# A change to a kernel

A Trainium2 kernel in raw Bass. Each change is traced through the code before it is run; then its result is given, and at the end why.

## The inputs

From the reference program:

~~~python
D_MODEL = 1024
BATCH = 1
SEQ = 512
DEPTH = 2
CHUNK = 64
N_MIXERS = 2
HEAD_SIZE = 64
N_HEADS = D_MODEL // HEAD_SIZE
D_FF = 4 * D_MODEL
CONV_WIDTH = 3
D_DECAY_LORA = 64
D_AAA_LORA = 64
D_MV_LORA = 32
D_GATE_LORA = 160
N_CONV_LAYERS = (DEPTH + 1) // 2
N_RWKV_LAYERS = DEPTH // 2
N_VRES = max(N_RWKV_LAYERS - 1, 0)
N_MOD = 6
NORM_EPS = 1e-6
GN_EPS = 64e-5
DEPTH_2 = 1
N_MEM = 256
RET_HEADS = 4
RET_DV = D_MODEL // 2 // RET_HEADS
RET_DK = RET_DV // 2
RET_QK_W = RET_HEADS * RET_DK
RET_V_W = RET_HEADS * RET_DV
DIFF_HEADS = 4
DIFF_DH = D_MODEL // 2 // DIFF_HEADS // 2
DIFF_DV = 2 * DIFF_DH
DIFF_QK_W = DIFF_HEADS * 2 * DIFF_DH
DIFF_V_W = DIFF_HEADS * DIFF_DV
MIX_W = RET_V_W + DIFF_V_W
IN_COLS = 2 * RET_QK_W + 2 * RET_V_W + 2 * DIFF_QK_W + DIFF_V_W
XATTN_HEADS = 4
XATTN_DH = D_MODEL // XATTN_HEADS
D_FF_2 = ((8 * D_MODEL // 3 + 127) // 128) * 128
RET_CHUNK = 128
Q_BLOCK = 128
ROPE_BASE = 10000.0
EPS = 1e-6
_drawn_inputs = setup_inputs
def setup_inputs(seed=0):
    out = dict(first_inputs(seed))
    for name, value in second_inputs(seed + 1).items():
        if name != "x":
            out[name + "_2"] = value
    return out
def setup_inputs(seed=0):
    import zlib
    import numpy as np
    out = dict(_drawn_inputs(seed))
    spreads = {}
    factors = {'rw_w1': 8.0,
     'rw_w2': 8.0,
     'rw_a0': 6.881,
     'rw_a1': 6.792,
     'rw_a2': 6.791,
     'rw_k_k': 2.892,
     'rw_ln_w': 6.559,
     'rw_ln_b': 8.0,
     'ffn1_norm_2': 6.202,
     'mix_norm_2': 3.218,
     'ret_out_norm_2': 8.0,
     'diff_lq1_2': 4.721,
     'diff_lk1_2': 8.0,
     'diff_out_norm_2': 25.355,
     'xattn_norm_2': 8.0,
     'mem_norm_2': 8.0,
     'ffn2_norm_2': 21.338,
     'final_norm_2': 8.016}
    for name, (base, spread) in spreads.items():
        noise = np.random.default_rng([zlib.crc32(name.encode()), seed]).standard_normal(out[name].shape)
        drawn = base * np.exp(spread * noise) if base else spread * noise
        out[name] = __import__('jax').numpy.asarray(drawn.astype(out[name].dtype))
    for name, factor in factors.items():
        out[name] = (out[name] * factor).astype(out[name].dtype)
    return out
~~~

## The kernel

This version passes the check below. Parts that the changes do not touch are left out, as marked.

~~~python
from contextlib import ExitStack
import math
from concourse import mybir
F32 = mybir.dt.float32
F32R = mybir.dt.float32r
U32 = mybir.dt.uint32
ALU = mybir.AluOpType
ACT = mybir.ActivationFunctionType
AX = mybir.AxisListType.X
MUL, ADD, SUB, MAXO = ALU.mult, ALU.add, ALU.subtract, ALU.max
VECS = ["g00", "g01", "g10", "g11", "final_g", "cw0", "cw1", "cw2",
        "mu0", "mu1", "mu2", "mu3", "mu4", "mu5", "w0", "a0", "k_k", "k_a", "r_k", "ln_w", "ln_b",
        "ffn1_norm", "mix_norm", "xattn_norm", "mem_norm", "ffn2_norm", "final_norm",
        "ret_norm", "diff_norm"]
VOFF = {n: 8 * i for i, n in enumerate(VECS)}
NRAW = 4
NSPLIT = 3
# ... lines 18 to 30 left out
DEPTH_K = {n: kc for n, _, _, kc in PROJ}
# ... lines 32 to 40 left out
WANT = pieces()
FIRST = {}
LAST = {}
for _u, _p in enumerate(WANT):
    FIRST.setdefault(_p[0], _u)
    LAST[_p[0]] = _u
HALT = FIRST["gw2"]
WHOLE = [u for n in ("da1", "ga1", "da2", "gb1") for u in range(FIRST[n], LAST[n] + 1)]
SPLIT = [u for u in range(len(WANT)) if u not in WHOLE]
SLOT = {u: (i - SPLIT.index(HALT)) % NSPLIT for i, u in enumerate(SPLIT)}
EARLIER = {u: SPLIT[i - NSPLIT] for i, u in enumerate(SPLIT) if i >= NSPLIT and not HALT <= u < HALT + NSPLIT}
POOLED = range(FIRST["w_in"] + 8, LAST["w_in"] + 1)
def steps(name):
    for u in range(FIRST[name], LAST[name] + 1):
        _, kind, a, k0, n = WANT[u]
        if kind == "m":
            mms = [(a, k0 + i, i) for i in range(n)]
            ended = [a] if k0 + n == DEPTH_K[name] else []
        else:
# ... lines 60 to 65 stand in the diff
        self.value = {}
        self.counted = False
        self.count = dict.fromkeys(sems, 0)
    def again(self):
        self.counted = True
        self.count = dict.fromkeys(self.sems, 0)
    def up(self, sem, *events, by=1):
        self.count[sem] += by
        for e in events:
            self.value[e] = (self.sems[sem], self.count[sem])
        return self.sems[sem], by
    def at(self, *event):
        return self.value[event] if self.counted else (None, 0)
class Waits:
# ... lines 80 to 82 left out
    def wait_ge(self, sem, value):
        if self.eng is not None and self.passed.get(sem.name, 0) < value:
            self.passed[sem.name] = value
            self.eng.wait_ge(sem, value)
class Counted:
    def then_inc(self, sem, by):
        return self
# ... lines 90 to 94 left out
class Banks:
# ... lines 96 to 100 left out
        self.before = {}
        self.held = set()
    def take(self, key, hold=False):
# ... lines 104 to 109 left out
        earlier, self.before[b], self.place[key] = self.before.get(b), key, b
        return b, earlier
    def take_two(self, key, hold=False):
# ... lines 113 to 116 left out
        earlier = [self.before[i] for i in (b, b + 1) if i in self.before]
        self.before[b] = self.before[b + 1] = key
        self.place[key] = b
# ... lines 120 to 122 left out
    def release(self, key, n=1):
        for i in range(n):
            self.held.discard(self.place[key] + i)
# ... lines 126 to 131 left out
def key_order():
    at = [[] for _ in range(25)]
    for f in range(8):
        at[f].append(("mix", 40 + f))
    for f, i in enumerate([1, 2, 4, 5, 7, 8, 9, 10]):
# ... lines 137 to 188 left out
SUMS = {"ret": HEADS[0:4], "diff": HEADS[4:7], "last": HEADS[7:8]}
SUMS_OF = {x: b for b, xs in SUMS.items() for x in xs}
FIRST_COL = {"ret": 0, "diff": 16, "last": 28}
# ... lines 192 to 194 left out
    at = [[] for _ in range(30)]
# ... lines 196 to 223 left out
    at[18] = [("out", 0), ("out", 1)] + at[18] + [("out", 2)] + [("spread", "diff", hh) for hh in range(3)]
# ... lines 225 to 238 left out
    at = [[] for _ in range(20)]
# ... lines 240 to 258 left out
def build(nc, D, out):
    ctx = ExitStack()
    with ctx:
# ... lines 262 to 269 left out
        S = Signals({n: ctx.enter_context(nc.semaphore("s_" + n)) for n in names})
        B = Banks()
        ps = ctx.enter_context(nc.psum_tensor("ps", [128, 8, 512], F32))
        X = sb("X", [128, 8, 512])
# ... lines 274 to 278 left out
        ones = sb("ones", [128, 128])
# ... lines 280 to 295 left out
        RG = SQ + 8192
        WK = RG + 40960
# ... lines 298 to 300 left out
        sqt = [sqa[:, 0], sqa[:, 1]]
        acc, rstd = sqa[:, 2], sqa[:, 3]
        raw_ = at_("raw", RG, [128, NRAW, 1024])
        WHs = at_("WHs", RG + 16384, [128, NSPLIT, 1024], F32R)
        WLs = at_("WLs", RG + 16384 + 4096 * NSPLIT, [128, NSPLIT, 1024], F32R)
        HH = at_("HH", WK, [128, 8, 512], F32R)
        HL = at_("HL", WK + 16384, [128, 8, 512], F32R)
# ... lines 308 to 317 left out
        ML = [at_("M%df" % i, WK + 32800 + 32768 * i, [128, 8, 512]) for i in range(2)]
        MW = {n: at_("M" + n, WK + o, [128, 8, 512]) for n, o in (("d", 49184), ("a", 65568), ("g", 81952))}
# ... lines 320 to 363 left out
        XF = X[:, :, :].rearrange("p f t -> p (f t)")
# ... lines 365 to 370 left out
        mA, mR, m1 = [over(msk[:, 64 * i:64 * i + 64], 4) for i in (0, 1, 3)]
# ... lines 372 to 395 left out
        h = lambda k: (HH[:, k], HL[:, k])
# ... lines 397 to 409 left out
        def taken(*key):
            return ps[:, B.place[key]]
        def taken_two(*key):
            return ps[:, B.place[key]:B.place[key] + 2]
        def odd(x, n):
            return x.rearrange("p (n two b) -> p n two b", two=2, b=n)[:, :, 1]
        def pe_program(pe, on):
            def bank(*key, hold=False):
                b, earlier = B.take(key, hold)
                if earlier is not None:
                    on.wait_ge(*S.at("free", *earlier))
                return ps[:, b]
            def bank_two(*key, hold=False):
                b, earlier = B.take_two(key, hold)
                for x in earlier:
                    on.wait_ge(*S.at("free", *x))
                return ps[:, b:b + 2]
# ... lines 427 to 459 stand in the diff
                        if events:
# ... lines 461 to 466 stand in the diff
                        after(u - FIRST[name])
            def turn(o, x, events, sem, cols=4):
                for j in range(cols):
                    t = pe.transpose(o[:, 128 * j:128 * j + 128], x(j), ident[:, :])
                t.then_inc(*S.up(sem, *events))
            on.wait_ge(*S.at("tables"))
            norm("a")
            dense("cw_in", h, lambda k: ("HL", "a", k))
            dense("cw_out", hm, lambda k: ("zlo", k))
            for layer in (0,):
                norm("m0")
                dense("mw1_0a", h, lambda k: ("HL", "m0", k))
                dense("mw2_0a", hm, lambda k: ("mlo", "mw1_0a", k))
                dense("mw1_0b", h, lambda k: ("HL", "m0", k))
                dense("mw2_0b", hm, lambda k: ("mlo", "mw1_0b", k))
# ... lines 482 to 485 left out
            def gates(name):
                w, o = raw(FIRST[name]), bank(name, 0)
                for k in range(8):
                    on.wait_ge(*S.at("xlo", 24 + k))
                    t = pe.matmul(o, w[:, 128 * k:128 * k + 128], MW["g"][:, k], start=k == 0, stop=k == 7)
                t.then_inc(*S.up("mm_dense", ("full", name, 0), ("used", FIRST[name])))
            dense("wv", xm(0), lambda k: ("xlo", k))
            w, o = raw(FIRST["da1"]), bank("da1", 0)
            for k in range(8):
                for p, x in enumerate("da"):
                    on.wait_ge(*S.at("xlo", 8 + 8 * p + k))
                    t = pe.matmul(o[half(p)], w[:, 128 * k + 64 * p:128 * k + 64 * p + 64], MW[x][:, k], start=k == 0, stop=k == 7)
            t.then_inc(*S.up("mm_dense", ("full", "da1", 0), ("used", FIRST["da1"])))
            gates("ga1")
            w = raw(FIRST["da2"])
            on.wait_ge(*S.at("inner", 0))
            on.wait_ge(*S.at("inner", 1))
            for m in range(8):
                for p, name in enumerate(("dw2", "aw2")):
                    o = bank(name, m)
                    t = pe.matmul(o, w[half(p), 128 * m:128 * m + 128], T64[half(p)], start=True, stop=True)
                    t.then_inc(*S.up("mm_dense", ("full", name, m), ("used", FIRST["da2"])))
            gates("gb1")
            def keys(i):
                for what, f in KEYS[i]:
                    if what == "sums":
                        o = bank("sums", f)
# ... lines 513 to 518 left out
                    if what == "spread":
                        o = bank("unit", f)
# ... lines 521 to 527 left out
            dense("wk", xm(0), lambda k: ("xlo", 32 + k), after=keys)
            dense("wr", xm(1), lambda k: ("xlo", 40 + k), after=lambda i: keys(i + 12))
            def ready(c, f):
                on.wait_ge(*S.at("l", f))
                on.wait_ge(*S.at("a2", f))
                on.wait_ge(*S.at("K2", f))
                on.wait_ge(*S.at("R", f))
# ... lines 535 to 698 left out
            def gate_out(m):
# ... lines 700 to 703 left out
                for k in range(2):
                    on.wait_ge(*S.at("lo", u + k))
# ... lines 706 to 710 left out
                t.then_inc(*S.up("mm_dense", ("full", "gw2", m), ("used", u), ("used", u + 1)))
            for x in SCAN:
# ... lines 713 to 725 left out
                if x[0] == "bonus" and x[2] == 1:
# ... lines 727 to 729 left out
                    pe.matmul(o, bones[:, :], sqt[f % 2], start=True, stop=True).then_inc(*S.up("mm_scan", ("full", "bonus", f)))
# ... lines 731 to 749 left out
            def norms_within(i):
                if i == 0:
# ... lines 752 to 756 left out
                    t.then_inc(*S.up("mm_norm", ("full", "norm", "fg2")))
# ... lines 758 to 764 left out
            def attend(what, *x):
# ... lines 766 to 821 left out
                if what == "sum":
# ... lines 823 to 827 left out
                    for c in range(4):
                        col = 4 * SUMS[batch].index(x) + c
# ... lines 830 to 833 left out
                if what == "spread":
                    batch = SUMS_OF[x]
                    col = FIRST_COL[batch] + 4 * SUMS[batch].index(x)
# ... lines 837 to 842 left out
                if what == "msum":
                    o = bank("norm", "mem")
                    on.wait_ge(*S.at("acc", "mem", 7))
                    for c in range(2):
                        t = pe.matmul(o[:, c:c + 1], acc[:, 128 * c:128 * c + 128], ones[:, 0:1], start=True, stop=True)
                    t.then_inc(*S.up("mm_norm", ("full", "norm", "mem")))
                if what == "mspread":
                    o = bank("rb", "mem", hold=True)
                    on.wait_ge(*S.at("rec", "mem"))
# ... lines 852 to 854 left out
                    t.then_inc(*S.up("mm_norm", ("full", "rb", "mem")))
                if what == "mend":
                    B.release(("rb", "mem"))
            def attend_in(first):
                def mid(i, place, places):
                    if i >= first and i - first + (18 if first == 0 else 0) < len(ATTENTION):
                        row = ATTENTION[i - first + (18 if first == 0 else 0)]
                        for j, x in enumerate(row):
                            if (j + 1) * places // (len(row) + 1) == place:
                                attend(*x)
# ... lines 865 to 872 left out
            def recall(what, n):
# ... lines 874 to 885 left out
                if what == "turn":
                    o = bank("xt", n)
                    on.wait_ge(*S.at("xshared", n))
                    turn(o, lambda j: EBx[:, n % 4, 128 * j:128 * j + 128], [("full", "xt", n)], "mm_attn", 2)
                if what == "read":
                    for e in range(2):
                        o = bank("xo", n, e)
# ... lines 893 to 900 left out
            def recall_in(first):
                def mid(i, place, places):
                    row = MEMORY[first + i]
                    for j, x in enumerate(row):
                        if (j + 1) * places // (len(row) + 1) == place:
                            recall(*x)
                return mid
            dense("wkv", lambda k: (MNs[:, 0, k], MNs[:, 1, k]), lambda k: ("mnlo", k), n=256, after=norm_beside)
            dense("wq", h, lambda k: ("HL", "xa", k), mid=recall_in(0))
            dense("wo", lambda k: (OX[0][:, k], OX[1][:, k]), lambda k: ("oxlo", k), mid=recall_in(8))
            ffn(2, "f2")
            norm("end")
        def act_program(act, on):
            weights = [0]
            warmed = [0]
            def ahead(u, limit):
                while weights[0] < min(u + AHEAD + 1, limit):
                    v = weights[0]
                    weights[0] += 1
                    if v in WHOLE:
                        continue
                    n = 128 * WANT[v][4]
                    on.wait_ge(*S.at("raw", v))
                    if v in EARLIER:
                        on.wait_ge(*S.at("used", EARLIER[v]))
# ... lines 926 to 932 left out
                    act.activation(WHs[:, SLOT[v], 0:n], raw_[:, v % NRAW, 0:n], ACT.Copy).then_inc(*S.up("w_hi", ("hi", v)))
# ... lines 934 to 938 left out
                    on.wait_ge(*S.at("warm", i - 1))
                act.activation(st[:, 7:8], eps6[:, 0:1], func).then_inc(*S.up("a_warm", ("warm", i)))
            def dense(name, evac=None, after=None):
                limit = HALT if FIRST[name] < HALT else len(WANT)
                for u, _, ended in steps(name):
                    ahead(u, limit)
                    if after:
                        after(u - FIRST[name])
                    for m in ended:
                        if evac:
                            evac(m)
            def root(tag):
                on.wait_ge(*S.at("full", "norm", tag))
                on.wait_ge(*S.at("eps"))
# ... lines 953 to 960 stand in the diff
            def norm_within(tag):
                def after(i):
                    if i == 0:
                        root(tag)
                    if i == 2:
                        spread(tag)
                return after
            def square(tag, f, src, n=512):
                if f >= 2:
                    on.wait_ge(*S.at("acc", tag, f - 2))
                act.activation(sqt[f % 2][:, 0:n], src, ACT.Square).then_inc(*S.up("a_norm", ("sq", tag, f)))
            def residual(name):
                def evac(m):
# ... lines 974 to 978 left out
                    on.wait_ge(*S.at("X", to, m))
                    square(tag, m, X[:, m])
                    if name in GAINS:
                        act.activation(HH[:, m], X[:, m], ACT.Identity,
                                       scale=gains(name)[:, m:m + 1]).then_inc(*S.up("a_in", ("HH", tag, m)))
                    if name == "mw2_1b":
                        if m:
                            on.wait_ge(*S.at("acc2", m - 1))
                        act.activation(r1, X[:, m], ACT.Square, scale=vc("final_g", m)).then_inc(*S.up("a_norm", ("sq2", m)))
                return evac
            def shifted(tag, layer, j, f):
                on.wait_ge(*S.at("t", tag, f))
                act.activation(HH[:, f], sqt[f % 2], ACT.Identity, bias=md(layer, j, f)).then_inc(*S.up("a_in", ("HH", tag, f)))
            on.wait_ge(*S.at("cb"))
            act.activation(sqt[0], cbc[:, 0:512], ACT.Sigmoid).then_inc(*S.up("a_norm", ("csig", 0)))
            act.activation(sqt[1], cbc[:, 512:1024], ACT.Sigmoid).then_inc(*S.up("a_norm", ("csig", 1)))
            on.wait_ge(*S.at("X", "x0", 7))
            for f in range(8):
                if f < 2:
                    on.wait_ge(*S.at("cs", f))
                square("a", f, X[:, f])
# ... lines 1000 to 1004 left out
            def conv(n):
                j, what = n // 3, n % 3
                if what == 0:
# ... lines 1008 to 1010 left out
                    act.activation(cg[j % 2], taken("cw_in", n), ACT.Copy).then_inc(*S.up("a_evac", ("cg", j), ("free", "cw_in", n)))
                if what == 2:
                    on.wait_ge(*S.at("zb", j))
                    act.activation(HM[:, 0, j], cv[j % 4], ACT.Copy).then_inc(*S.up("a_evac", ("zhi", j)))
            dense("cw_in", conv, lambda i: shifted("a", 0, 0, i + 2) if i < 6 else None)
            dense("cw_out", residual("cw_out"))
            def hidden(name):
                def evac(m):
                    on.wait_ge(*S.at("full", name, m))
                    if m >= 4:
                        on.wait_ge(*S.at("mlo", name, m - 4))
                    act.activation(tmp_[:, m % 4], taken(name, m), ACT.Relu).then_inc(*S.up("a_evac", ("relu", name, m), ("free", name, m)))
                    on.wait_ge(*S.at("relu", name, m))
                    act.activation(HM[:, 0, m], tmp_[:, m % 4], ACT.Square).then_inc(*S.up("a_evac", ("mhi", name, m)))
# ... lines 1025 to 1037 left out
            def mix_first(t):
# ... lines 1039 to 1041 left out
                if t // 8 == 4:
                    on.wait_ge(*S.at("used", LAST["wv"]))
                dst = ML[i][:, f] if t // 8 in (0, 4) else MW[i][:, f]
                act.activation(dst, H[:, f, 1:513], ACT.Identity,
                               scale=omu[:, 8 * mu + f:8 * mu + f + 1]).then_inc(*S.up("a_mix", ("mixa", t)))
            def mix_high(t):
                i, f = MIXES[t // 8][1], t % 8
                on.wait_ge(*S.at("mixb", t))
                act.activation(MX[i][0][:, f], ML[i][:, f], ACT.Copy).then_inc(*S.up("a_mix", ("xhi", t)))
# ... lines 1051 to 1066 left out
            def copied(name, key, dst):
                def evac(m):
                    if m % 2:
                        on.wait_ge(*S.at("full", name, m))
                        act.activation(dst[:, m], taken(name, m), ACT.Copy).then_inc(*S.up("a_evac", (key, m), ("free", name, m)))
                return evac
            def value(m):
                on.wait_ge(*S.at("full", "wv", m))
                act.activation(V[:, m], taken("wv", m), ACT.Copy).then_inc(*S.up("a_evac", ("V", m), ("free", "wv", m)))
# ... lines 1076 to 1095 left out
            for m in range(8):
                on.wait_ge(*S.at("full", "dw2", m))
                on.wait_ge(*S.at("kept"))
                act.activation(X[:, m], taken("dw2", m), ACT.Sigmoid, bias=vc("w0", m)).then_inc(*S.up("a_evac", ("sg", m), ("free", "dw2", m)))
# ... lines 1100 to 1102 left out
            def keys(i):
                for what, f in KEYS[i]:
                    if what == "mix":
                        mix_high(f)
                    if what == "ex":
                        on.wait_ge(*S.at("used", LAST["gb1"]))
                        on.wait_ge(*S.at("lc2", f))
                        act.activation(K[:, f], X[:, f], ACT.Exp, scale=-SC).then_inc(*S.up("a_mix", ("ex", f)))
# ... lines 1111 to 1123 left out
                    if what == "lead":
                        on.wait_ge(*S.at("used", LAST["wk"]))
                        on.wait_ge(*S.at("fc", f))
                        on.wait_ge(*S.at("ex", f))
                        act.activation(c64(L[:, f])[:, :, 1:64], c64(X[:, f])[:, :, 0:63], ACT.Exp, scale=SC).then_inc(*S.up("a_mix", ("l1", f)))
                        act.activation(L[:, f, 0:512:64], lmid[:, f, :], ACT.Exp, scale=-SC).then_inc(*S.up("a_mix", ("l0", f)))
                        on.wait_ge(*S.at("l1", f))
                        act.activation(X[:, f], X[:, f], ACT.Exp, scale=SC).then_inc(*S.up("a_mix", ("e", f)))
# ... lines 1132 to 1139 left out
            def moved(dst, src, *key, event):
                on.wait_ge(*S.at("full", *key))
                act.activation(dst, src, ACT.Copy).then_inc(*S.up("a_scan", event, ("free", *key)))
            def group(c, hf, part):
                g = 2 * c + hf
                if part == "w":
                    for u in range(2):
                        dst = Wkb[c % 3][half(u)].rearrange("p (q n) -> p q n", q=2)[:, :, 256 * hf:256 * hf + 256]
# ... lines 1148 to 1158 left out
            def through(c, u, part):
# ... lines 1160 to 1164 left out
                if part == "ls" and cc:
                    on.wait_ge(*S.at("full", "ys", cc))
                    for p in range(2):
                        act.activation(YT[half(p), :, 64 * cc:64 * cc + 64], by64(taken("ys", cc, p)[half(p)]),
                                       ACT.Copy).then_inc(*S.up("a_scan", ("ys", cc), ("free", "ys", cc, p)))
# ... lines 1170 to 1181 left out
            for x in SCAN:
                if x[0] == "norm":
                    group_norm(*x[1:])
                if x == ("gate_in",):
                    on.wait_ge(*S.at("Y", 2, 1))
                    for j in range(2):
                        on.wait_ge(*S.at("gk", j))
                        act.activation(GHs[:, 0, j], GH[:, j], ACT.Copy).then_inc(*S.up("a_scan", ("ghhi", j)))
# ... lines 1190 to 1205 left out
            for m in range(8):
# ... lines 1207 to 1209 left out
                act.activation(MX[0][0][:, m], YT[:, m], ACT.Copy).then_inc(*S.up("a_in", ("oghi", m)))
            dense("w_o", residual("w_o"))
            mlp(1)
            def norms_within(i):
                if i == 0:
                    root("fg")
                    on.wait_ge(*S.at("ms2"))
                    act.activation(r4[:, 4:8], r4[:, 4:8], ACT.Sqrt, scale=1.0 / 1024, bias=one).then_inc(*S.up("a_norm", ("root2",)))
# ... lines 1218 to 1222 left out
            def ffn(n, tag):
                waiting = []
                def finish():
                    j = waiting.pop(0)
                    on.wait_ge(*S.at("h3", n, j))
                    act.activation(HID[:, 0, j], pr[2 * (j % 4) + 1], ACT.Copy).then_inc(*S.up("a_in", ("hhi", n, j)))
                def evac(m):
# ... lines 1230 to 1235 left out
                    act.activation(sqt[j % 2], pr[2 * (j % 4)], ACT.Sigmoid).then_inc(*S.up("a_evac", ("sg", n, j)))
# ... lines 1237 to 1243 left out
            def attend(what, *x):
                if what == "vt":
                    k = x[0]
                    dst, c = (rvT, k - 4) if k < 8 else (dvT, k - 20)
                    on.wait_ge(*S.at("full", "turned", k))
                    act.activation(dst[:, :, 128 * c:128 * c + 128], q4(taken("turned", k)),
                                   ACT.Copy).then_inc(*S.up("a_attn", ("vt", k), ("free", "turned", k)))
# ... lines 1251 to 1253 left out
                if what == "store":
# ... lines 1255 to 1258 left out
                    act.activation(sqt[i % 2], taken("o", *x), ACT.Square).then_inc(*S.up("a_attn", ("squared", *x)))
                    if x[0] == "ret":
                        on.wait_ge(*S.at("full", "rs", 7 if x[1] < 2 else 15))
                    act.activation(so(*x), taken("o", *x), ACT.Copy).then_inc(*S.up("a_attn", ("stored", *x), ("free", "o", *x)))
# ... lines 1263 to 1285 left out
                if what == "turn":
# ... lines 1287 to 1293 left out
                    act.activation(atb[:, hh % 2, 0:i + 1, 128 * i:128 * i + 128],
                                   taken("dt", n)[:, 0:128 * (i + 1)].rearrange("p (j q) -> p j q", q=128),
                                   ACT.Copy).then_inc(*S.up("a_attn", ("atb", n), ("free", "dt", n)))
                if what == "root":
                    batch = x[0]
                    col, n = FIRST_COL[batch], 4 * len(SUMS[batch])
# ... lines 1300 to 1307 left out
                if what == "out":
# ... lines 1309 to 1311 left out
                    on.wait_ge(*S.at("used", LAST["w_in"]))
                    act.activation(HH[:, j], so(kind, hh), ACT.Copy,
                                   scale=1.0 if kind == "ret" else 1.0 - LAMBDA_INIT).then_inc(*S.up("a_attn", ("ohi", j)))
                if what == "msq":
                    f = x[0]
                    on.wait_ge(*S.at("mem"))
# ... lines 1318 to 1320 left out
                if what == "msum":
                    on.wait_ge(*S.at("full", "norm", "mem"))
                    act.activation(r4[:, 0:2], taken("norm", "mem")[:, 0:2], ACT.Sqrt, scale=1.0 / 1024,
                                   bias=one).then_inc(*S.up("a_norm", ("root", "mem"), ("free", "norm", "mem")))
                if what == "ml":
                    f = x[0]
                    on.wait_ge(*S.at("t", "mem", f))
                    on.wait_ge(*S.at("full", "o", "diff", 3))
                    act.activation(MNs[:, 0, f], MEM[:, f], ACT.Copy).then_inc(*S.up("a_in", ("mnhi", f)))
# ... lines 1330 to 1340 left out
            def norm_beside(i):
# ... lines 1342 to 1345 left out
                if 4 <= i < 12:
                    f = i - 4
                    on.wait_ge(*S.at("t", "xa", f))
                    act.activation(HH[:, f], sqt[f % 2], ACT.Copy).then_inc(*S.up("a_in", ("HH", "xa", f)))
            def key_value(m):
                if m % 2:
                    on.wait_ge(*S.at("full", "wkv", m))
                    o = KTm[:, m] if m < 8 else VFm[:, m - 8]
                    act.activation(o, taken("wkv", m)[:, 0:256], ACT.Copy).then_inc(*S.up("a_evac", ("kv", m), ("free", "wkv", m)))
            def recall(what, n):
                if what == "mv":
                    on.wait_ge(*S.at("full", "mv", n))
                    act.activation(MV[:, :, 128 * n:128 * n + 128], q2(taken("mv", n)[:, 0:256]),
                                   ACT.Copy).then_inc(*S.up("a_attn", ("MV", n), ("free", "mv", n)))
# ... lines 1360 to 1366 left out
                if what == "turn":
# ... lines 1368 to 1371 left out
                    act.activation(PTx[:, hh % 2, :, 128 * i:128 * i + 128], q2(taken("xt", n)[:, 0:256]),
                                   ACT.Copy).then_inc(*S.up("a_attn", ("ptx", n), ("free", "xt", n)))
                if what == "read":
                    for e in range(2):
                        on.wait_ge(*S.at("full", "xo", n, e))
                        act.activation(OX[0][:, 2 * n + e], taken("xo", n, e), ACT.Copy).then_inc(*S.up("a_attn", ("oxhi", 2 * n + e)))
# ... lines 1378 to 1387 left out
        def dve_program(dve, on):
            weights = [0]
            ada_next = [16]
            def ahead(u, limit):
                while weights[0] < min(u + AHEAD + 1, limit):
                    v = weights[0]
                    weights[0] += 1
                    if v in POOLED or v in WHOLE:
                        continue
                    s, n = SLOT[v], 128 * WANT[v][4]
                    on.wait_ge(*S.at("hi", v))
                    dve.tensor_tensor(WLs[:, s, 0:n], raw_[:, v % NRAW, 0:n], WHs[:, s, 0:n].bitcast(F32),
                                      SUB).then_inc(*S.up("w_lo", ("lo", v)))
            def dense(name, evac=None, after=None):
                limit = HALT if FIRST[name] < HALT else len(WANT)
                for u, _, ended in steps(name):
                    ahead(u, limit)
                    if after:
                        after(u - FIRST[name])
                    for m in ended:
# ... lines 1408 to 1416 left out
                if u >= 96:
                    return
                ada_next[0] += 1
                dot(u, ada[:, u % NADA])
                if u % 8 == 7:
                    dve.tensor_tensor(mod[:, u - 7:u + 1], mod[:, u - 7:u + 1], adab[:, u - 7:u + 1],
                                      ADD).then_inc(*S.up("v_mod", ("mod", u // 8)))
            def inverse(tag):
                on.wait_ge(*S.at("root", tag))
                dve.reciprocal(r4[:, 0:4], r4[:, 0:4]).then_inc(*S.up("v_norm", ("rec", tag)))
            def norm_within(tag):
                def after(i):
                    if i == 0:
# ... lines 1430 to 1435 stand in the diff
                else:
                    on.wait_ge(*S.at("acc", tag, f - 1))
                    dve.tensor_tensor(acc[:, 0:n], acc[:, 0:n], sqt[f % 2][:, 0:n], ADD).then_inc(*S.up("v_norm", ("acc", tag, f)))
            def residual(name):
                def evac(m):
                    of, to, tag = RESIDUAL[name]
                    on.wait_ge(*S.at("full", name, m))
                    if of in ("x0", "back"):
                        on.wait_ge(*S.at("X", of, 7))
                    else:
                        on.wait_ge(*S.at("X", of, m))
                    if isinstance(GATE[name], tuple):
                        on.wait_ge(*S.at("mod", 6 * GATE[name][0] + GATE[name][1]))
                    dve.scalar_tensor_tensor(out=X[:, m], in0=taken(name, m), scalar=gate(name, m), in1=X[:, m], op0=MUL,
                                             op1=ADD).then_inc(*S.up("v_evac", ("X", to, m), ("free", name, m)))
                    if tag:
                        add_square(tag, m)
                    if name in GAINS:
                        on.wait_ge(*S.at("HH", tag, m))
                        dve.scalar_tensor_tensor(out=HL[:, m], in0=X[:, m], scalar=gains(name)[:, m:m + 1], in1=HH[:, m].bitcast(F32),
                                                 op0=MUL, op1=SUB).then_inc(*S.up("v_in", ("HL", tag, m)))
                    if name == "mw2_1b":
                        on.wait_ge(*S.at("sq2", m))
                        if m == 0:
                            dve.tensor_copy(acc2, r1).then_inc(*S.up("v_norm", ("acc2", m)))
                        else:
                            on.wait_ge(*S.at("acc2", m - 1))
# ... lines 1463 to 1471 stand in the diff
                scaled(tag, f, sqt[f % 2], coef[:, f:f + 1])
            def shifted(tag, layer, j, f):
                on.wait_ge(*S.at("HH", tag, f))
                dve.scalar_tensor_tensor(out=HL[:, f], in0=sqt[f % 2], scalar=md(layer, j, f), in1=HH[:, f].bitcast(F32), op0=ADD,
                                         op1=SUB).then_inc(*S.up("v_in", ("HL", tag, f)))
            def coefficients(tag, layer, j, gname):
                on.wait_ge(*S.at("mod", 6 * layer + j))
                on.wait_ge(*S.at("mod", 6 * layer + j + 1))
                dve.scalar_tensor_tensor(out=coef[:, 0:8], in0=mod[:, layer * 48 + (j + 1) * 8:layer * 48 + (j + 2) * 8], scalar=1.0,
                                         in1=vc(gname, 0, 8), op0=ADD, op1=MUL).then_inc(*S.up("v_mod", ("coef", tag)))
                on.wait_ge(*S.at("coef", tag))
            dve.memset(ones[:, :], 1.0).then_inc(*S.up("v_const", ("ones",)))
            dve.memset(eps6[:, 0:1], 1e-6).then_inc(*S.up("v_const"))
            dve.memset(eps6[:, 1:2], 64e-5).then_inc(*S.up("v_const", ("eps",)))
            for i in range(2):
                on.wait_ge(*S.at("csig", i))
                dve.tensor_tensor(cbc[:, 512 * i:512 * i + 512], cbc[:, 512 * i:512 * i + 512], sqt[i],
# ... lines 1489 to 1492 left out
            def first(f):
                on.wait_ge(*S.at("vec"))
                for u in (8 + f, f):
                    dot(u, ada1[:, u])
                    dve.tensor_tensor(mod[:, u:u + 1], mod[:, u:u + 1], adab[:, u:u + 1], ADD).then_inc(*S.up("v_mod", ("col", u)))
                on.wait_ge(*S.at("col", 8 + f))
# ... lines 1499 to 1506 left out
            def conv(n):
# ... lines 1508 to 1513 left out
                if what == 1:
# ... lines 1515 to 1521 left out
                    if j >= 4:
                        on.wait_ge(*S.at("zlo", j - 4))
# ... lines 1524 to 1530 left out
                if what == 2:
# ... lines 1532 to 1534 left out
                    on.wait_ge(*S.at("zhi", j))
                    dve.tensor_tensor(HM[:, 1, j], cv[c], HM[:, 0, j].bitcast(F32), SUB).then_inc(*S.up("v_in", ("zlo", j)))
            dense("cw_in", conv, lambda i: first(i + 2) if i < 6 else ada_step())
            dense("cw_out", residual("cw_out"), ada_step)
            def hidden(name):
                def evac(m):
                    x = tmp_[:, m % 4]
                    on.wait_ge(*S.at("mhi", name, m))
                    dve.tensor_tensor(x, x, x, MUL).then_inc(*S.up("v_evac", ("t2", name, m)))
                    on.wait_ge(*S.at("t2", name, m))
                    dve.tensor_tensor(HM[:, 1, m], x, HM[:, 0, m].bitcast(F32), SUB).then_inc(*S.up("v_in", ("mlo", name, m)))
# ... lines 1546 to 1570 left out
            def mix_sum(t):
# ... lines 1572 to 1576 left out
                dve.scalar_tensor_tensor(out=x, in0=H[:, f, 0:512], scalar=vc("mu%d" % mu, f), in1=x, op0=MUL,
                                         op1=ADD).then_inc(*S.up("v_mix", ("mixb" if split else "xlo", t)))
            def mix_low(t):
                i, f = MIXES[t // 8][1], t % 8
                on.wait_ge(*S.at("xhi", t))
                dve.tensor_tensor(MX[i][1][:, f], ML[i][:, f], MX[i][0][:, f].bitcast(F32),
                                  SUB).then_inc(*S.up("v_mix", ("xlo", t)))
# ... lines 1584 to 1599 left out
            def copied(name, key, dst):
                def evac(m):
                    if m % 2 == 0:
                        on.wait_ge(*S.at("full", name, m))
                        dve.tensor_copy(dst[:, m], taken(name, m)).then_inc(*S.up("v_evac", (key, m), ("free", name, m)))
# ... lines 1605 to 1619 left out
            on.wait_ge(*S.at("used", LAST["da1"]))
# ... lines 1621 to 1627 left out
            on.wait_ge(*S.at("used", LAST["da2"]))
# ... lines 1629 to 1631 left out
            def keys(i):
                for what, f in KEYS[i]:
# ... lines 1634 to 1646 left out
                    if what == "factor":
                        on.wait_ge(*S.at("lc2", f))
                        dve.tensor_copy(fct[:, f, :], X[:, f, 63:512:64]).then_inc(*S.up("v_mix", ("fc", f)))
# ... lines 1650 to 1671 left out
            def receptance(m):
                on.wait_ge(*S.at("full", "wr", m))
                on.wait_ge(*S.at("e", m))
                dve.tensor_tensor(R[:, m], taken("wr", m), X[:, m], MUL).then_inc(*S.up("v_mix", ("R", m), ("free", "wr", m)))
# ... lines 1676 to 1679 left out
            def group(c, hf, part):
                g = 2 * c + hf
                T, Pm, XT = units(Tb[c % 3], hf), Pb[c % 2], XTb[c % 2]
                if part in ("pa", "pk"):
# ... lines 1684 to 1686 left out
                    if part == "pa":
                        on.wait_ge(*S.at("R", 7))
                        dve.tensor_tensor(fj(T), near, m1, MUL).then_inc(*S.up("v_scan", ("T0", c, hf)))
# ... lines 1690 to 1715 left out
            def through(c, u, part):
                cc = 2 * c + u
                Wk = Wkb[c % 3]
                if part == "ls" and cc:
                    for hf in range(2):
                        on.wait_ge(*S.at("w", c, hf, u))
                    for p in range(2):
                        on.wait_ge(*S.at("full", "ls", cc, p))
                        dst = Wk[half(u), 512 * p:512 * p + 512]
                        dve.tensor_tensor(dst, dst, taken("ls", cc, p)[half(u)], ADD).then_inc(*S.up("v_scan", ("wk", cc, p), ("free", "ls", cc, p)))
# ... lines 1726 to 1789 left out
            for m in range(8):
# ... lines 1791 to 1795 left out
                if m % 2 == 0:
                    on.wait_ge(*S.at("oghi", m))
                    dve.tensor_tensor(MX[0][1][:, m], YT[:, m], MX[0][0][:, m].bitcast(F32), SUB).then_inc(*S.up("v_in", ("oglo", m)))
            dense("w_o", residual("w_o"))
            on.wait_ge(*S.at("vec"))
            dve.tensor_tensor(fg1, vc("final_g", 0, 8), vc("ffn1_norm", 0, 8), MUL).then_inc(*S.up("v_norm", ("fg1",)))
            on.wait_ge(*S.at("fg1"))
            mlp(1)
            def norms_within(i):
                ra, rb = r4[:, 0:4], r4[:, 4:8]
# ... lines 1806 to 1808 left out
                    dve.tensor_tensor(rb, ra, ra, MUL).then_inc(*S.up("v_norm", ("rr",)))
# ... lines 1810 to 1815 left out
                    dve.tensor_tensor(rb, rb, ra, MUL).then_inc(*S.up("v_norm", ("rec", "fg2")))
# ... lines 1817 to 1853 left out
            def attend(what, *x):
# ... lines 1855 to 1910 left out
                if what == "root":
                    batch = x[0]
                    col, n = FIRST_COL[batch], 4 * len(SUMS[batch])
# ... lines 1914 to 2055 left out
        def sp_program(sp, on):
            def weights(first, last):
                for v in range(first, last):
# ... lines 2059 to 2061 left out
                    src = D[name][a, k] if kind != "m" else D[name][a, :, 128 * k:128 * (k + n)]
# ... lines 2063 to 2108 left out
def kernel(**inp):
# ... lines 2110 to 2207 left out
    for n, v in d.items():
        v = np.ascontiguousarray(v)
        arrays["in_" + n] = v
        D[n] = nc.dram_tensor("in_" + n, v.shape, mb.dt.from_np(v.dtype), kind="ExternalInput").ap()
    D["x_keep"] = nc.dram_tensor("x_keep", (128, 8, 512), mb.dt.float32, kind="Internal").ap()
# ... lines 2213 to 2217 left out
~~~

## The check

Each version is built for the chip and then run in the instruction-level simulator with its race detector on. The run must end, and the outputs must be finite and agree with the reference within bounds. A version can fail by a data race, a semaphore race, a deadlock, NaN or inf, wrong values, a read of memory that it has not written, or a refusal by the build. The simulator fills memory that was never written with NaN and refuses most reads of bytes that still belong to an earlier tile.

## Change 1, to the kernel above

~~~diff
--- before.py
+++ after.py
@@ -60,6 +60,8 @@
             mms = [(a * n + i, k0, i) for i in range(n)]
             ended = [m for m, _, _ in mms] if k0 == DEPTH_K[name] - 1 else []
         yield u, mms, ended
+TWICE = ("a", "m0", "r", "m1")
+HIGH = {"HL": "HH", "zlo": "zhi", "mlo": "mhi", "xlo": "xhi", "oglo": "oghi", "hlo": "hhi", "olo": "ohi", "mnlo": "mnhi", "oxlo": "oxhi"}
 class Signals:
     def __init__(self, sems):
         self.sems = sems
@@ -427,33 +429,45 @@
             def total(tag, src=acc):
                 o = bank("norm", tag)
                 on.wait_ge(*S.at("ones"))
-                on.wait_ge(*S.at("acc", tag, 7))
+                on.wait_ge(*S.at("acc", tag, 6))
                 for c in range(4):
-                    t = pe.matmul(o[:, c:c + 1], src[:, 128 * c:128 * c + 128], ones[:, 0:1], start=True, stop=True)
+                    pe.matmul(o[:, c:c + 1], src[:, 128 * c:128 * c + 128], ones[:, 0:1], start=c == 0, stop=False)
+                on.wait_ge(*S.at("sq", tag, 7))
+                for c in range(4):
+                    t = pe.matmul(o[:, c:c + 1], sqt[1][:, 128 * c:128 * c + 128], ones[:, 0:1], start=False, stop=c == 3)
                 t.then_inc(*S.up("mm_norm", ("full", "norm", tag)))
-            def spread(tag, col=0):
-                o = bank("rb", tag)
+            def spread(tag, col=0, part="rb"):
+                o = bank(part, tag)
                 on.wait_ge(*S.at("rec", tag))
                 for c in range(col, col + 4):
                     w = r4[:, c:c + 1].to_broadcast([128, 128])
                     t = pe.matmul(o[:, 128 * (c - col):128 * (c - col) + 128], w, ident[:, :], start=True, stop=True)
-                t.then_inc(*S.up("mm_norm", ("full", "rb", tag)))
+                t.then_inc(*S.up("mm_norm", ("full", part, tag)))
             def norm(tag):
                 total(tag)
                 spread(tag)
+                if tag in TWICE:
+                    spread(tag, 0, "rb2")
+            def high(key):
+                return (HIGH[key[0]], *key[1:])
             def dense(name, x, ready, n=512, after=None, mid=None):
                 o = {}
                 for u, mms, ended in steps(name):
                     s = SLOT[u]
-                    on.wait_ge(*S.at("lo", u))
+                    apart = WANT[u][1] == "k" and not ended
+                    on.wait_ge(*S.at("hi", u))
                     for i, (m, k, c) in enumerate(mms):
                         if k == 0:
                             o[m] = bank(name, m, hold=True)[:, 0:n]
-                        on.wait_ge(*S.at(*ready(k)))
                         hi, lo = x(k)
                         w = slice(128 * c, 128 * c + 128)
+                        on.wait_ge(*S.at(*high(ready(k))))
                         pe.matmul(o[m], WHs[:, s, w], hi, start=k == 0, stop=False)
+                        if apart:
+                            continue
+                        on.wait_ge(*S.at(*ready(k)))
                         pe.matmul(o[m], WHs[:, s, w], lo, start=False, stop=False)
+                        on.wait_ge(*S.at("lo", u))
                         t = pe.matmul(o[m], WLs[:, s, w], hi, start=False, stop=k == DEPTH_K[name] - 1)
                         events = [("full", name, m)] if m in ended and k == DEPTH_K[name] - 1 else []
                         events += [("used", u)] if i == len(mms) - 1 else []
@@ -461,6 +475,17 @@
                             t.then_inc(*S.up("mm_dense", *events))
                         if mid:
                             mid(u - FIRST[name], i, len(mms))
+                    if apart:
+                        on.wait_ge(*S.at("lo", u))
+                        for m, k, c in mms:
+                            pe.matmul(o[m], WLs[:, s, 128 * c:128 * c + 128], x(k)[0], start=False, stop=False)
+                        for i, (m, k, c) in enumerate(mms):
+                            on.wait_ge(*S.at(*ready(k)))
+                            t = pe.matmul(o[m], WHs[:, s, 128 * c:128 * c + 128], x(k)[1], start=False, stop=False)
+                            if i == len(mms) - 1:
+                                t.then_inc(*S.up("mm_dense", ("used", u)))
+                            if mid:
+                                mid(u - FIRST[name], i, len(mms))
                     for m in ended:
                         B.release((name, m))
                     if after:
@@ -953,8 +978,9 @@
                 act.activation(r4[:, 0:4], taken("norm", tag)[:, 0:4], ACT.Sqrt, scale=1.0 / 1024,
                                bias=one).then_inc(*S.up("a_norm", ("root", tag), ("free", "norm", tag)))
             def spread(tag, o=rstd):
-                on.wait_ge(*S.at("full", "rb", tag))
-                act.activation(o, taken("rb", tag), ACT.Copy).then_inc(*S.up("a_norm", ("rstd", tag), ("free", "rb", tag)))
+                part = "rb2" if tag in TWICE else "rb"
+                on.wait_ge(*S.at("full", part, tag))
+                act.activation(o, taken(part, tag), ACT.Copy).then_inc(*S.up("a_norm", ("rstd", tag), ("free", part, tag)))
             def norm(tag):
                 root(tag)
                 spread(tag)
@@ -1430,6 +1456,8 @@
                         inverse(tag)
                 return after
             def add_square(tag, f, n=512):
+                if f == 7 and tag != "mem":
+                    return
                 on.wait_ge(*S.at("sq", tag, f))
                 if f == 0:
                     dve.tensor_copy(acc[:, 0:n], sqt[0][:, 0:n]).then_inc(*S.up("v_norm", ("acc", tag, f)))
@@ -1463,9 +1491,11 @@
                             dve.tensor_tensor(acc2, acc2, r1, ADD).then_inc(*S.up("v_norm", ("acc2", m)))
                 return evac
             def scaled(tag, f, dst, scalar):
-                on.wait_ge(*S.at("rstd", tag))
-                dve.scalar_tensor_tensor(out=dst, in0=X[:, f], scalar=scalar, in1=rstd, op0=MUL,
-                                         op1=MUL).then_inc(*S.up("v_norm", ("t", tag, f)))
+                at_once = tag in TWICE and f == 0
+                on.wait_ge(*(S.at("full", "rb", tag) if at_once else S.at("rstd", tag)))
+                free = [("free", "rb", tag)] if at_once else []
+                dve.scalar_tensor_tensor(out=dst, in0=X[:, f], scalar=scalar, in1=taken("rb", tag) if at_once else rstd, op0=MUL,
+                                         op1=MUL).then_inc(*S.up("v_norm", ("t", tag, f), *free))
             def shifted_by_norm(tag, f):
                 if f >= 2:
                     on.wait_ge(*S.at("HL", tag, f - 2))
~~~

### Trace

1. The diff, hunk by hunk.
   - It adds the tables `TWICE` and `HIGH`.
   - PE `total` waits for ("acc", tag, 6) and ("sq", tag, 7), and adds four matmuls on `sqt[1]` in the ("norm", tag) bank.
   - PE `spread` takes a `part`. `norm` runs it twice for TWICE tags, into banks ("rb", tag) and ("rb2", tag).
   - PE `dense` waits for `hi` and the high activation first. Non-final "k" pieces run as three passes.
   - ACT `spread` copies from rb2 for TWICE tags.
   - DVE `add_square` returns at f == 7 unless the tag is "mem".
   - DVE `scaled` reads bank rb directly at f == 0 for TWICE tags, and frees it.

2. `total`: does one start flag serve four columns? c=0 runs with `start=c == 0`. By the Trainium skill's PSUM page, that clears the written bits of the whole 2 KiB bank over the written quadrants, then sets column 0. Columns 1, 2 and 3 have clear bits and overwrite. The second loop has `start=False` for columns 0..3, all bits now set, so each adds its `sqt[1]` sum. The stop flag falls on the last matmul only, and that page gives the flag no effect. Each of the four columns holds sum(acc through f=6) plus sum(square 7).

3. Does `sqt[1]` hold square 7 when PE reads it? `square` writes `sqt[f % 2]`, so f=7 goes to `sqt[1]` and raises ("sq", tag, 7), which `total` awaits. Its predecessor there is f=5, read by DVE for acc 5. `square` at f=7 awaits ("acc", tag, 5) before overwriting. acc through 6 is complete at ("acc", tag, 6), and DVE no longer touches acc at 7. Eight squares are counted exactly once each.

4. Who overwrites `sqt[1]` next, now that PE is its reader? In the shifted path it is DVE `scaled` at f=1, which awaits ("rstd", tag). That follows rb2, rec, root and ("full", "norm", tag), which sits on the last `sqt[1]` matmul. The f=0 write lands in `sqt[0]` after ("full", "rb", tag), later on PE than `total`, and DVE itself read square 6. In the paths without `scaled`, ACT `root` awaits ("full", "norm", tag) before later ACT squares or sigmoids: ACT `dense` calls `after` before any `evac`, so root at i == 0 precedes them. This closes for printed paths.

5. Does anyone still wait on the removed ("acc", tag, 7)? The only printed one is PE "msum" with tag "mem", which `add_square` keeps through `tag != "mem"`. Inside `add_square` the wait on f−1 reaches 6 at most. `square` awaits f−2, at most 5. The fg2 sum issues its own increment separately, and its wait is among the lines left out. The skipped call also drops DVE's wait on ("sq", tag, 7), which covered ACT's reading of X[:, 7]. The next such X update follows the norm chain, and "mw2_1b" also awaits `sq2`.

6. `spread` twice: keys ("rb", "a") and ("rb2", "a") come from separate `bank` calls, each awaiting the free of the bank's earlier owner. Could the second call return the bank just filled? Then PE would wait for DVE's free of rb, which needs nothing of PE later than ("full", "rb", tag), already signalled. Even that case would not lock. In the ordinary case DVE reads one bank and ACT another, so no two engines meet.

7. `scaled` at f=0: in0 is X in SBUF, in1 a PSUM bank, the scalar a [P,1] coefficient in SBUF, the output SBUF. VectorE may take one PSUM tensor input, so the operands are legal. The bank holds 4×128 = 512 fp32 columns, matching dst. `S.up` records both ("t", tag, 0) and ("free", "rb", tag) at the instruction's own completion. For the other tags that ACT `spread` copies, `part` is "rb" and it frees that key, so each of those rb banks has one free. f=1 onward reads rstd and awaits it. Whether tags "r" and "m1" go through `norm` and `scaled` at f=0 lies in lines left out; "a" and "m0" are printed on the PE side.

8. rstd overwrites: ACT writes rstd for a new tag only after that tag's root and rec, which follow the previous tag's DVE reads through its dense outputs. Nothing moved there.

9. `HIGH` keys. ("HL", "a", k) → ("HH", "a", k), raised in ACT `shifted`. zlo→("zhi", j). ("mlo", name, k) → ("mhi", name, m). xlo→("xhi", t), raised by `mix_high` with the same t; t = 40+f comes from KEYS "mix". oglo→("oghi", m). ("hlo", n, k) → ("hhi", n, j). olo→("ohi", j), mnlo→("mnhi", f), oxlo→("oxhi", 2n+e). Each is attached to the ACT instruction that writes the high buffer, and each low is computed from it later. The calls for t = 0..7 and 32..39 are in lines left out; `mix_low` awaits `xhi` under the same index, so the event is one the program already needs.

10. `dense`, non-apart: the first matmul reads WHs after ("hi", u) and hi after its event; the second awaits the low activation; the third awaits ("lo", u) before WLs. `start` is at k == 0 on the first product only, and the full and used events stay on the last product.

11. `dense`, apart: say n=4, k0=0 of 8. Pass one takes four banks and writes WHs·hi with start. `continue` skips the rest, including `mid`. Pass two adds WLs·hi after lo(u). Pass three adds WHs·lo after the low event, raises used(u) at i=3, and calls `mid` n times. At k0=7 `ended` is non-empty, so apart is False and all three products plus the full events run. Three products per k, none doubled.

12. Is a weight slot overwritten too early? ACT awaits ("used", EARLIER[v]) before WHs, and DVE awaits ("hi", v) before WLs. used(u) sits on pass three's last matmul. The TensorE page states matmuls start and complete in program order, so it covers passes one and two. Pool's part is left out; it is governed by the same events.

13. Does moving `mid` after all of a piece's banks create a cycle? At k == 0 the dense banks are taken before the mids instead of between them. Each awaits an earlier owner whose matmuls were already issued, and held banks are excluded by `hold`. The body of `Banks.take` is left out, as are the scan's takes, which the extra rb2 banks shift in rotation; each take still awaits its owner's free.

14. Weighing: the finite sums agree, every new wait has a printed producer or an already required one, and no buffer loses its ordering. The riskiest new access is PE's read of `sqt[1]`, closed by `on.wait_ge(*S.at("sq", tag, 7))` before it and by root's wait on ("full", "norm", tag) after it. What remains is unseen callers for "r" and "m1" and bank rotation. The forecast is a pass.

Verdict before the run: it passes the check (chance of passing: 80 in 100).

### Result

The version passed the check. It also gave the right result on a Trainium2 chip.

## Why change 1 passed

A near version failed with a data race:

~~~text
PsumBankConflict: PSUM bank conflict (core 0): DVE READ(ps) and the earlier Activation READ(ps) both use PSUM bank 1, partitions 0-31, and nothing orders them: the earlier instruction is Activation instruction #13 and engine DVE is only synchronized with Activation instructions through #12.
Prior Instruction I-15079 : ACT Activation wait:S[s_mm_norm]>=2 out=[dt.float32@sqa_49_set+1536:[[2048, 128], [1, 512]]] in=[dt.float32@ps_set+512:[[4096, 128], [1, 512]], 0, 1, 0] func=ActivationFunctionType.Copy  update:S[s_a_norm]++1
[cut]
~~~

From that version to this one:

~~~diff
--- before.py
+++ after.py
@@ -61,4 +61,5 @@
             ended = [m for m, _, _ in mms] if k0 == DEPTH_K[name] - 1 else []
         yield u, mms, ended
+TWICE = ("a", "m0", "r", "m1")
 HIGH = {"HL": "HH", "zlo": "zhi", "mlo": "mhi", "xlo": "xhi", "oglo": "oghi", "hlo": "hhi", "olo": "ohi", "mnlo": "mnhi", "oxlo": "oxhi"}
 class Signals:
@@ -436,14 +437,16 @@
                     t = pe.matmul(o[:, c:c + 1], sqt[1][:, 128 * c:128 * c + 128], ones[:, 0:1], start=False, stop=c == 3)
                 t.then_inc(*S.up("mm_norm", ("full", "norm", tag)))
-            def spread(tag, col=0):
-                o = bank("rb", tag)
+            def spread(tag, col=0, part="rb"):
+                o = bank(part, tag)
                 on.wait_ge(*S.at("rec", tag))
                 for c in range(col, col + 4):
                     w = r4[:, c:c + 1].to_broadcast([128, 128])
                     t = pe.matmul(o[:, 128 * (c - col):128 * (c - col) + 128], w, ident[:, :], start=True, stop=True)
-                t.then_inc(*S.up("mm_norm", ("full", "rb", tag)))
+                t.then_inc(*S.up("mm_norm", ("full", part, tag)))
             def norm(tag):
                 total(tag)
                 spread(tag)
+                if tag in TWICE:
+                    spread(tag, 0, "rb2")
             def high(key):
                 return (HIGH[key[0]], *key[1:])
@@ -976,7 +979,7 @@
                                bias=one).then_inc(*S.up("a_norm", ("root", tag), ("free", "norm", tag)))
             def spread(tag, o=rstd):
-                on.wait_ge(*S.at("full", "rb", tag))
-                free = [] if tag in ("a", "m0", "r", "m1") else [("free", "rb", tag)]
-                act.activation(o, taken("rb", tag), ACT.Copy).then_inc(*S.up("a_norm", ("rstd", tag), *free))
+                part = "rb2" if tag in TWICE else "rb"
+                on.wait_ge(*S.at("full", part, tag))
+                act.activation(o, taken(part, tag), ACT.Copy).then_inc(*S.up("a_norm", ("rstd", tag), ("free", part, tag)))
             def norm(tag):
                 root(tag)
@@ -1489,7 +1492,7 @@
                 return evac
             def scaled(tag, f, dst, scalar):
-                at_once = tag in ("a", "m0", "r", "m1") and f == 0
+                at_once = tag in TWICE and f == 0
                 on.wait_ge(*(S.at("full", "rb", tag) if at_once else S.at("rstd", tag)))
-                free = [("free", "rb", tag)] if tag in ("a", "m0", "r", "m1") and f == 1 else []
+                free = [("free", "rb", tag)] if at_once else []
                 dve.scalar_tensor_tensor(out=dst, in0=X[:, f], scalar=scalar, in1=taken("rb", tag) if at_once else rstd, op0=MUL,
                                          op1=MUL).then_inc(*S.up("v_norm", ("t", tag, f), *free))
~~~

The easiest place to break was the reciprocal-root broadcast. VectorE now reads it straight from PSUM at f == 0 (`in1=taken("rb", tag) if at_once else rstd`), while ScalarE copies the same values into `rstd`.

In the near version both read ("rb", tag), each after the same PE event. Its ScalarE line took `taken("rb", tag)` with an empty `free` list, and VectorE waited for `rstd` only from f == 1 on, with the bank's free on its f == 1 instruction. That protected the bank's reuse, but nothing ordered the f == 0 read against the copy. The message names the pair: `DVE READ(ps)` and the earlier `Activation READ(ps)` in bank 1. I-15079 waits `S[s_mm_norm]>=2`, which fits the first norm: `total` raises it to one, `spread` to two.

Here `spread(tag, 0, "rb2")` fills a second copy and `part = "rb2" if tag in TWICE else "rb"` sends ScalarE there. Each reader frees its own key. If the allocator returned the same bank, PE would first wait for VectorE's free of `rb`.

The deciding rule is that two engines may not use one bank and quadrant at once, two reads included. It comes from the message, and the Trainium skill's PSUM page agrees, reporting hardware errors and wrong data for colliding reads. The near version on a chip: not run.

The trace in hindsight. The forecast was right. Step 6 decided it: it gave the two readers separate keys and showed that a shared bank would still be ordered by the free of `rb`; step 7 matched VectorE's free to ("rb", tag). Step 14 ranked the `sqt[1]` read as riskiest, though the near failure concerned the bank pair of step 6.

Recounted: four plus four matmuls in `total`, 4 × 128 = 512 columns, three products per k in `dense`.

Step 7 ("r" and "m1" callers), step 9 (t = 0..7 and 32..39), step 12 ("it is governed by the same events") and step 13 ("held banks are excluded by `hold`") rested on left-out lines. The pass settles these for the run checked.

To carry over. When a change lets a second engine read a PSUM result that another engine already copies, check that the two reads are ordered or use different banks; sharing the producer's event orders neither against the other, and two reads also conflict.
